# A change to a kernel

A Trainium2 kernel in Tile for eight cores. Each change is traced through the code before it is run; then its result is given, and at the end why.

## The inputs

From the reference program:

~~~python
D_MODEL = 1024
BATCH = 1
SEQ = 512
DEPTH = 2
HEAD_DIM = 64
BLK = 128
NEG = -1e30
RMS_EPS = 1e-6
FOX_HEADS = 8
DIL_HEADS = 8
DIL_BRANCHES = ((128, 1), (512, 4), (2048, 16))
MLA_HEADS = 8
MLA_Q_RANK = 384
MLA_KV_RANK = 256
MLA_NOPE = 64
MLA_ROPE = 32
MLA_V = 64
ROPE_THETA = 10000.0
SWA_Q_HEADS = 8
SWA_KV_HEADS = 2
SWA_WINDOW = 128
N_GROUPS = 4
EXPERTS_PER_GROUP = 8
N_EXPERTS = N_GROUPS * EXPERTS_PER_GROUP
EXPERT_TOPK = 2
D_EXPERT = 256
EVEN_SPLIT = [FOX_HEADS * HEAD_DIM] * 3 + [FOX_HEADS] + [DIL_HEADS * HEAD_DIM] * 3
EVEN_IN = sum(EVEN_SPLIT)
EVEN_MIX = (FOX_HEADS + DIL_HEADS) * HEAD_DIM
ODD_SPLIT = [MLA_Q_RANK, MLA_KV_RANK, MLA_ROPE, SWA_Q_HEADS * HEAD_DIM, SWA_KV_HEADS * HEAD_DIM, SWA_KV_HEADS * HEAD_DIM]
ODD_IN = sum(ODD_SPLIT)
ODD_MIX = MLA_HEADS * MLA_V + SWA_Q_HEADS * HEAD_DIM
N_EVEN = (DEPTH + 1) // 2
N_ODD = DEPTH // 2
kernel_name = "hybrid_fox_dilated_mla_swa_hmoe"
F32 = jnp.float32
~~~

The reference program's inputs, by name, type and shape, before any split over the cores:

~~~text
x: bfloat16 [1, 512, 1024]
attn_norm: bfloat16 [2, 1024]
ffn_norm: bfloat16 [2, 1024]
final_norm: bfloat16 [1024]
e_w_in: bfloat16 [1, 1024, 3080]
e_b_f: bfloat16 [1, 8]
e_w_out: bfloat16 [1, 1024, 1024]
o_w_in: bfloat16 [1, 1024, 1440]
o_q_norm: bfloat16 [1, 384]
o_kv_norm: bfloat16 [1, 256]
o_w_uq: bfloat16 [1, 384, 768]
o_w_ukv: bfloat16 [1, 256, 1024]
o_sinks: bfloat16 [1, 8]
o_w_out: bfloat16 [1, 1024, 1024]
moe_w_group: bfloat16 [2, 1024, 4]
moe_b_group: bfloat16 [2, 4]
moe_w_router: bfloat16 [2, 1024, 32]
moe_b_router: bfloat16 [2, 32]
moe_w_gate: bfloat16 [2, 4, 8, 1024, 256]
moe_w_up: bfloat16 [2, 4, 8, 1024, 256]
moe_w_down: bfloat16 [2, 4, 8, 256, 1024]
~~~

## The kernel

This version passes the check below.

~~~python
import numpy as np
import ml_dtypes
import concourse.bass as bass
from concourse import mybir
BF = mybir.dt.bfloat16
HF = mybir.dt.float16
F32 = mybir.dt.float32
U32 = mybir.dt.uint32
ACTF = mybir.ActivationFunctionType
ALU = mybir.AluOpType
AX = mybir.AxisListType
ALL8 = ("core_a", "core_b", "hbm")
GROUPS = [list(range(8))]
P = 128
CAP = 64
NEG = -1e30
EPS = 1e-6
QSC = 96.0 ** -0.5
def input_shard_spec():
    return {
        "e_b_f": (None, ALL8),
        "o_sinks": (None, ALL8),
        "o_w_uq": (None, None, ALL8),
        "o_w_ukv": (None, None, ALL8),
        "moe_w_gate": (None, ("core_a", "core_b"), "hbm", None, None),
        "moe_w_up": (None, ("core_a", "core_b"), "hbm", None, None),
        "moe_w_down": (None, ("core_a", "core_b"), "hbm", None, None),
    }
def _bf16_tables():
    q = np.arange(P)[:, None]
    k = np.arange(P)[None, :]
    cols = {}
    cols["ident"] = np.eye(P)
    cols["causal"] = np.where(k <= q, 0.0, NEG)
    hi, lo = [], []
    for d in (3, 2, 1, 0):
        dist = q - k + d * P
        n = (dist <= 128).astype(int) + (dist % 4 == 0) + (dist % 16 == 0)
        n = np.where(dist >= 0, n, 0)
        l = np.where(n > 0, np.log(np.maximum(n, 1).astype(np.float64)), NEG)
        h = l.astype(np.float32).astype(ml_dtypes.bfloat16).astype(np.float64)
        hi.append(h)
        lo.append(np.where(n > 0, l - h, 0.0))
    cols["thi"] = np.concatenate(hi, 1)
    cols["tlo"] = np.concatenate(lo, 1)
    band = []
    for d in (1, 0):
        dist = q - k + d * P
        band.append(np.where((dist >= 0) & (dist <= 127), 0.0, NEG))
    cols["band"] = np.concatenate(band, 1)
    cols["tri"] = (q <= k).astype(np.float32)
    cols["stri"] = (q < k).astype(np.float32)
    cols["ones"] = np.ones((P, P))
    e = np.zeros((P, 4, 64))
    for j in range(4):
        for p in range(P):
            e[p, j, j * 16 + p % 16] = 1.0
    cols["sel"] = e.reshape(P, 256)
    cols["iota1"] = np.broadcast_to(np.arange(1, CAP + 1), (P, CAP))
    off, parts, c = {}, [], 0
    for n, a in cols.items():
        off[n] = (c, a.shape[1])
        c += a.shape[1]
        parts.append(np.asarray(a, np.float32))
    return np.concatenate(parts, 1).astype(ml_dtypes.bfloat16), off
def _rope():
    inv = 10000.0 ** (-np.arange(0, 32, 2, dtype=np.float64) / 32)
    ang = np.arange(512)[:, None] * inv[None, :]
    return np.cos(ang), np.sin(ang)
def _f32_tables():
    cos, sin = _rope()
    cols = {}
    cols["identf"] = np.eye(P)
    cols["pair"] = (np.arange(P)[:, None] % 64 == np.arange(P)[None, :] % 64).astype(np.float32)
    qt = np.ones((P, 512))
    qt[64:80] = cos.T
    qt[80:96] = cos.T
    qt[96:112] = sin.T
    qt[112:128] = sin.T
    cols["ropeq"] = qt * QSC
    off, parts, c = {}, [], 0
    for n, a in cols.items():
        off[n] = (c, a.shape[1])
        c += a.shape[1]
        parts.append(np.asarray(a, np.float32))
    return np.concatenate(parts, 1).astype(np.float32), off
def _slope_rows():
    t = np.arange(512)
    r = np.zeros((8, 3, 512), np.float32)
    for h in range(8):
        s = 2.0 ** -(h + 1)
        r[h, 0] = s * (t // 256) * 256
        r[h, 1] = s * (t % 256)
    return r.astype(np.float16)
def kernel(tc, ins, outs):
    nc = tc.nc
    out = outs[0]
    pid = nc.sync.partition_id()
    cb_np, cbo = _bf16_tables()
    cf_np, cfo = _f32_tables()
    cos, sin = _rope()
    iou_d = nc.inline_tensor(np.ascontiguousarray(np.broadcast_to(np.arange(32), (64, 32))).astype(np.uint32), name="iotau")
    cb_d = nc.inline_tensor(cb_np, name="cbt")
    cf_d = nc.inline_tensor(cf_np, name="cft")
    slope_d = nc.inline_tensor(_slope_rows(), name="slopet")
    rk_d = nc.inline_tensor(np.concatenate([cos, cos, -sin, sin], 1).astype(np.float32), name="rkt")
    pos_np = (2.0 ** -(np.arange(8) + 1))[:, None, None] * (np.arange(4)[None, None, :] * P + np.arange(P)[None, :, None])
    idh_d = nc.inline_tensor(np.eye(P).astype(np.float16), name="identht")
    pos_d = nc.inline_tensor(pos_np.astype(np.float32), name="slopepos")
    x = ins["x"]
    from contextlib import ExitStack
    with ExitStack() as st:
        cp = st.enter_context(tc.sbuf_pool(name="cp", bufs=1))
        wp = st.enter_context(tc.sbuf_pool(name="wp", bufs=1))
        bp = st.enter_context(tc.sbuf_pool(name="bp", bufs=3))
        ap = st.enter_context(tc.sbuf_pool(name="ap", bufs=1))
        kp = st.enter_context(tc.sbuf_pool(name="kp", bufs=2))
        sp = st.enter_context(tc.sbuf_pool(name="sp", bufs=2))
        pp = st.enter_context(tc.psum_pool(name="pp", bufs=7))
        wmp = st.enter_context(tc.psum_pool(name="wmp", bufs=1))
        ET = mybir.EngineType
        st.enter_context(tc.manual_schedule(engines={ET.SP, ET.PE}))
        def ps(shape, dt=F32, name="ps"):
            return pp.tile(shape, dt, name=name, tag="ps")
        def warm(n, rhs):
            w = wmp.tile([P, 512], F32, name="warm", tag="warm")
            for _ in range(n):
                nc.tensor.matmul(w[:], lhsT=identh[:], rhs=rhs, start=True, stop=True)
        gate_n = [0]
        def sp_gate(src):
            d = nc.dram_tensor("gate%d" % gate_n[0], [1, 1], src.dtype)
            gate_n[0] += 1
            nc.sync.dma_start(out=d[:, :], in_=src)
        def big(shape, dt, name):
            return bp.tile(shape, dt, name=name, tag="big")
        pre = cp.tile([P, 8], F32, name="pre")
        nc.vector.memset(pre[:], 0.0)
        nc.scalar.activation(pre[:, 4:8], pre[:, 0:4], ACTF.Exp)
        xt = big([P, 4, 1024], BF, "xt")
        for i in range(4):
            nc.sync.dma_start(out=xt[:, i, :], in_=x[0, i * P:(i + 1) * P, :])
        identh = cp.tile([P, P], HF, name="identh")
        nc.scalar.dma_start(out=identh[:], in_=idh_d[:, :])
        g0b = cp.tile([P, 8], BF, name="g0b")
        nc.scalar.dma_start(out=g0b[:], in_=ins["attn_norm"][0].rearrange("(k p) -> p k", p=P))
        w0 = wp.tile([P, 8, 385], BF, name="w0", tag="w0")
        win = ins["e_w_in"][0]
        for c, base in ((4, 1024), (5, 2568), (6, 1536), (0, 0), (1, 1544), (2, 512), (3, 2056)):
            if c == 6:
                src = win[:, bass.ds(pid + base, 1)]
                dst = w0[:, :, 384:385]
            else:
                src = win[:, bass.ds(pid * 64 + base, 64)]
                dst = w0[:, :, c * 64:(c + 1) * 64]
            nc.sync.dma_start(out=dst, in_=src.rearrange("(k p) c -> p k c", p=P))
        bfb = cp.tile([P, 1], BF, name="bfb")
        nc.sync.dma_start(out=bfb[:], in_=ins["e_b_f"][0].partition_broadcast(P))
        cb = cp.tile([P, cb_np.shape[1]], BF, name="cb")
        nc.sync.dma_start(out=cb[:], in_=cb_d[:, :])
        cf = cp.tile([P, cf_np.shape[1]], F32, name="cf")
        def C(n, a=0, b=None):
            o, w = cbo[n]
            return cb[:, o + a:o + (w if b is None else b)]
        def CF(n):
            o, w = cfo[n]
            return cf[:, o:o + w]
        ident = C("ident")
        g0 = cp.tile([P, 8], F32, name="g0")
        nc.vector.tensor_copy(g0[:], g0b[:])
        xo = ap.tile([P, 512], BF, name="xo")
        for h in range(2):
            nc.sync.dma_start(out=xo[h * 64:(h + 1) * 64, :], in_=x[0, bass.ds(pid * 64, 64), h * 512:(h + 1) * 512])
        qa = [ap.tile([P, 512], HF, name="qa%d" % h) for h in range(2)]
        ka = [ap.tile([P, 512], HF, name="ka%d" % h) for h in range(2)]
        nc.vector.memset(qa[0][64:67, :], 16.0)
        nc.vector.memset(qa[1][64:67, :], 1.0)
        nc.sync.dma_start(out=ka[1][64:67, :], in_=slope_d[bass.ds(pid, 1), :, :].rearrange("a r t -> (a r) t"))
        wo_t = [wp.tile([P, 8, 1024], BF, name="wo%d" % l, tag="wo") for l in range(1)]
        def load_wo(wt, src):
            for hh in range(2):
                for half in range(2):
                    nc.sync.dma_start(
                        out=wt[half * 64:(half + 1) * 64, :, hh * 512:(hh + 1) * 512],
                        in_=src[half * 512:(half + 1) * 512, hh * 512:(hh + 1) * 512].rearrange("(r p) d -> p r d", p=64))
        load_wo(wo_t[0], ins["e_w_out"][0])
        def moe_small(l):
            wr_b = cp.tile([P, 8, 40], BF, name="wrb%d" % l)
            nc.gpsimd.memset(wr_b[:, :, 4:8], 0.0)
            nc.sync.dma_start(out=wr_b[:, :, 0:4], in_=ins["moe_w_group"][l].rearrange("(k p) c -> p k c", p=P))
            nc.sync.dma_start(out=wr_b[:, :, 8:40], in_=ins["moe_w_router"][l].rearrange("(k p) c -> p k c", p=P))
            gf = cp.tile([P, 8], BF, name="gf%d" % l)
            nc.sync.dma_start(out=gf[:], in_=ins["ffn_norm"][l].rearrange("(k p) -> p k", p=P))
            wr = cp.tile([P, 8, 40], F32, name="wr%d" % l)
            nc.gpsimd.tensor_tensor(out=wr[:], in0=wr_b[:], in1=gf[:].unsqueeze(2).to_broadcast([P, 8, 40]), op=ALU.mult)
            bb = cp.tile([64, 40], BF, name="bb%d" % l)
            nc.gpsimd.memset(bb[:, 4:8], -3e38)
            nc.sync.dma_start(out=bb[:, 0:4], in_=ins["moe_b_group"][l].partition_broadcast(64))
            nc.sync.dma_start(out=bb[:, 8:40], in_=ins["moe_b_router"][l].partition_broadcast(64))
            gf32 = cp.tile([P, 8], F32, name="gff%d" % l)
            nc.gpsimd.tensor_copy(gf32[:], gf[:])
            return wr, bb, gf32
        def gbc(src, name):
            g = cp.tile([P, 512], BF, name=name)
            for h in range(2):
                nc.sync.dma_start(out=g[h * 64:(h + 1) * 64, :], in_=src[h * 512:(h + 1) * 512].partition_broadcast(64))
            return g
        def expert_loads(l):
            res, up, down = [], [], []
            for e in range(4):
                t = [wp.tile([P, 8, 256], BF, name="wg%d_%d" % (l, e), tag="wg%d" % e),
                     wp.tile([P, 8, 256], BF, name="wu%d_%d" % (l, e), tag="wu%d" % e),
                     wp.tile([P, 2, 1024], BF, name="wd%d_%d" % (l, e), tag="wd%d" % e)]
                res.append(t)
                for n, dst, lst in (("moe_w_gate", t[0], up), ("moe_w_up", t[1], up), ("moe_w_down", t[2], down)):
                    lst.append(lambda n=n, dst=dst, e=e: nc.sync.dma_start(out=dst[:], in_=ins[n][l, 0, e].rearrange("(k p) f -> p k f", p=P)))
            return res, up, down
        ms = [moe_small(0)]
        nc.sync.dma_start(out=cf[:], in_=cf_d[:, :])
        iou = cp.tile([64, 32], U32, name="iou")
        nc.sync.dma_start(out=iou[:], in_=iou_d[:, :])
        e0, up0, down0 = expert_loads(0)
        ew = [e0]
        for f in up0:
            f()
        invn = cp.tile([P, 1], F32, name="invn")
        nc.gpsimd.memset(invn[0:64, :], 1.0 / 384)
        nc.gpsimd.memset(invn[64:128, :], 1.0 / 256)
        negh = cp.tile([P, 4], F32, name="negh")
        nc.gpsimd.memset(negh[:], -0.5)
        def pow_rsqrt(dst, src):
            nc.gpsimd.tensor_tensor(out=dst, in0=src, in1=negh[0:src.shape[0], 0:src.shape[-1]], op=ALU.pow)
        xs = big([P, 4, 1024], HF, "xs")
        warm(10, identh[:].unsqueeze(1).to_broadcast([P, 4, P]))
        ss = sp.tile([P, 4], F32, name="ss")
        rs = sp.tile([P, 4], F32, name="rs")
        for i in range(4):
            junk = kp.tile([P, 1024], BF, name="junk")
            if i % 2 == 0:
                nc.scalar.activation(junk[:], xt[:, i, :], ACTF.Square, accum_out=ss[:, i:i + 1])
            else:
                nc.vector.scalar_tensor_tensor(out=junk[:], in0=xt[:, i, :], scalar=1.0, in1=xt[:, i, :], op0=ALU.mult, op1=ALU.mult, accum_out=ss[:, i:i + 1])
            m = sp.tile([P, 1], F32, name="m")
            nc.vector.tensor_scalar(out=m[:], in0=ss[:, i:i + 1], scalar1=1.0 / 1024, scalar2=EPS, op0=ALU.mult, op1=ALU.add)
            pow_rsqrt(rs[:, i:i + 1], m[:])
            nc.vector.tensor_scalar_mul(xs[:, i, :], xt[:, i, :], rs[:, i:i + 1])
        hT = big([P, 8, 512], HF, "hT")
        for k in range(8):
            t = ps([P, 512], HF, "tp")
            for i in range(4):
                nc.tensor.transpose(t[:, i * P:(i + 1) * P], xs[:, i, k * P:(k + 1) * P], identh[:])
            if k % 2:
                nc.scalar.activation(hT[:, k, :], t[:], ACTF.Copy, scale=g0[:, k:k + 1])
            else:
                nc.vector.tensor_scalar_mul(hT[:, k, :], t[:], g0[:, k:k + 1])
        vt = ap.tile([P, 4, P], HF, name="vt")
        zt = sp.tile([P, 4], F32, name="zt")
        for i in range(4):
            v = ps([P, 129], F32, "v")
            for k in range(8):
                nc.tensor.matmul(v[:], lhsT=hT[:, k, i * P:(i + 1) * P], rhs=w0[:, k, 256:385], start=k == 0, stop=k == 7)
            nc.scalar.copy(vt[:, i, :], v[:, 0:128])
            nc.vector.tensor_scalar(out=zt[:, i:i + 1], in0=v[:, 128:129], scalar1=bfb[:], scalar2=None, op0=ALU.add)
        for t, (wc, dst) in enumerate(((0, qa), (128, ka))):
            q = ps([P, 512], F32, "qk")
            for k in range(8):
                nc.tensor.matmul(q[:], lhsT=w0[:, k, wc:wc + P], rhs=hT[:, k, :], start=k == 0, stop=k == 7)
            if t == 0:
                nc.vector.tensor_scalar_mul(dst[0][0:64, :], q[0:64, :], 0.125)
                nc.scalar.activation(dst[1][0:64, :], q[64:128, :], ACTF.Copy, scale=0.125)
            else:
                nc.vector.tensor_copy(dst[0][0:64, :], q[0:64, :])
                nc.scalar.copy(dst[1][0:64, :], q[64:128, :])
        az = sp.tile([P, 4], F32, name="az")
        nc.vector.scalar_tensor_tensor(out=az[:], in0=zt[:], scalar=-1.0, in1=zt[:], op0=ALU.mult, op1=ALU.min)
        ez = sp.tile([P, 4], F32, name="ez")
        nc.scalar.activation(ez[:], az[:], ACTF.Exp)
        lz = sp.tile([P, 4], F32, name="lz")
        nc.scalar.activation(lz[:], ez[:], ACTF.Ln, bias=1.0)
        nc.scalar.activation(pre[:, 4:8], lz[:], ACTF.Exp)
        mz = sp.tile([P, 4], F32, name="mz")
        nc.vector.tensor_scalar(out=mz[:], in0=zt[:], scalar1=-1.0, scalar2=0.0, op0=ALU.mult, op1=ALU.max)
        nlf = sp.tile([P, 4], F32, name="nlf")
        nc.vector.tensor_add(nlf[:], mz[:], lz[:])
        def split3(dst, src, n):
            r1 = sp.tile([P, 4], F32, name="r1")
            r2 = sp.tile([P, 4], F32, name="r2")
            nc.vector.tensor_copy(dst[:, :, 0], src)
            nc.vector.tensor_sub(r1[:, :n], src, dst[:, :, 0])
            nc.vector.tensor_copy(dst[:, :, 1], r1[:, :n])
            nc.vector.tensor_sub(r2[:, :n], r1[:, :n], dst[:, :, 1])
            nc.vector.tensor_copy(dst[:, :, 2], r2[:, :n])
        l3 = sp.tile([P, 4, 3], BF, name="l3")
        split3(l3, nlf[:], 4)
        def attend_all(jobs, OT, eng_of, hooks):
            n_jobs = len(jobs)
            st_ = [dict() for _ in jobs]
            def stage_s(t):
                J = jobs[t]
                i, j0 = J["i"], J["j0"]
                n = (i + 1 - j0) * P
                S = ps([P, 512], F32, "S")
                nc.tensor.matmul(S[:, :n], lhsT=J["Q"][0:J["kd"], i * P:(i + 1) * P], rhs=J["K"][0:J["kd"], j0 * P:(i + 1) * P], start=True, stop=True)
                for (m, a, b) in J["masks"]:
                    nc.tensor.matmul(S[:, a:b], lhsT=ident, rhs=m, start=False, stop=True, skip_group_check=True)
                st_[t]["S"], st_[t]["n"] = S, n
            def stage_max(t):
                J, S, n = jobs[t], st_[t]["S"], st_[t]["n"]
                nm = ap.tile([P, 1], F32, name="nm", bufs=4)
                nc.vector.tensor_reduce(out=nm[:], in_=S[:, :n], axis=AX.X, op=ALU.max, negate=True)
                if J["sink"] is not None:
                    nm2 = ap.tile([P, 1], F32, name="nm2", bufs=4)
                    nc.vector.tensor_scalar(out=nm2[:], in0=nm[:], scalar1=J["sink"][1], scalar2=None, op0=ALU.min)
                    nm = nm2
                st_[t]["nm"] = nm
            def stage_exp(t):
                J, S, n, nm = jobs[t], st_[t]["S"], st_[t]["n"], st_[t]["nm"]
                pb = ap.tile([P, 512], HF, name="pb", bufs=4)
                den = ap.tile([P, 2], F32, name="den", bufs=4)
                nc.scalar.activation(pb[:, :n], S[:, :n], ACTF.Exp, bias=nm[:], accum_out=den[:, 0:1])
                if J["sink"] is not None:
                    nc.scalar.activation(den[:, 1:2], J["sink"][0], ACTF.Exp, bias=nm[:])
                st_[t]["pb"], st_[t]["den"] = pb, den
            def stage_norm(t):
                J, den = jobs[t], st_[t]["den"]
                if J["sink"] is not None:
                    nc.vector.tensor_scalar(out=den[:, 0:1], in0=den[:, 0:1], scalar1=den[:, 1:2], scalar2=None, op0=ALU.add)
                rc = ap.tile([P, 1], F32, name="rc", bufs=4)
                nc.vector.reciprocal(rc[:], den[:, 0:1])
                st_[t]["rc"] = rc
            def stage_t(t):
                J, n, pb = jobs[t], st_[t]["n"], st_[t]["pb"]
                pt = ps([P, 512], HF, "pt")
                for j in range(n // P):
                    nc.tensor.transpose(pt[:, j * P:(j + 1) * P], pb[:, j * P:(j + 1) * P], identh[:])
                st_[t]["pt"] = pt
            def stage_cp(t):
                n, pt = st_[t]["n"], st_[t]["pt"]
                pts = ap.tile([P, 512], HF, name="pts", bufs=3)
                if eng_of(t):
                    nc.scalar.copy(pts[:, :n], pt[:, :n])
                else:
                    nc.vector.tensor_copy(pts[:, :n], pt[:, :n])
                st_[t]["pts"] = pts
            def stage_pv(t):
                J, n, pts = jobs[t], st_[t]["n"], st_[t]["pts"]
                o = ps([P, 64], F32, "o")
                nb = n // P
                for j in range(nb):
                    nc.tensor.matmul(o[:], lhsT=pts[:, j * P:(j + 1) * P], rhs=J["v"](j + J["j0"]), start=j == 0, stop=j == nb - 1)
                h = J["half"] * 64
                nc.vector.tensor_scalar_mul(ob[:, J["i"], h:h + 64], o[:], st_[t]["rc"][:])
            def stage_out(t):
                J = jobs[t]
                if not J["last"]:
                    return
                i = J["i"]
                ot = ps([P, P], HF, "ot")
                nc.tensor.transpose(ot[:], ob[:, i, :], identh[:])
                nc.scalar.copy(OT[:, i * P:(i + 1) * P], ot[:])
            ob = ap.tile([P, 4, P], HF, name="ob")
            Q0 = jobs[0]["Q"][:, :] if jobs[0]["kd"] == P else identh[:].unsqueeze(1).to_broadcast([P, 4, P])
            with tc.manual_schedule(engines={ET.DVE, ET.Activation}):
                ok = lambda t: 0 <= t < n_jobs
                ok = lambda t: 0 <= t < n_jobs
                for s_ in range(n_jobs + 4):
                    if ok(s_):
                        stage_s(s_)
                        stage_max(s_)
                        stage_exp(s_)
                    if ok(s_ - 2):
                        stage_norm(s_ - 2)
                        stage_t(s_ - 2)
                        stage_cp(s_ - 2)
                    if s_ in hooks:
                        hooks[s_]()
                    warm(1, Q0)
                    if ok(s_ - 3):
                        stage_pv(s_ - 3)
                    if ok(s_ - 4):
                        stage_out(s_ - 4)
        def a2a_o(OT):
            oall = ap.tile([P, 8, 64], HF, name="oall")
            with tc.collective(replica_groups=GROUPS, shared_outs=[oall[:]], sems=1) as cc:
                (r,) = cc.sems
                cc.remote_dma_broadcast_einops(oall[:], OT[:].rearrange("p (s u) -> p s u", s=8), remote_sem=r, rearrange="R p S u -> S p R u")
                cc.wait_inc(r, 16, acquire=[oall[:]])
            return oall
        def wout(oall, wt, res):
            y = ps([P, 512], F32, "wo")
            for r in range(8):
                for h in range(2):
                    nc.tensor.matmul(y[h * 64:(h + 1) * 64, :], lhsT=oall[:, r, :], rhs=wt[:, r, h * 512:(h + 1) * 512], start=r == 0, stop=r == 7)
            hn = ap.tile([P, 512], F32, name="hres", bufs=2)
            nc.vector.tensor_add(hn[:], y[:], res)
            return hn
        def rstd_of(h):
            junk = kp.tile([P, 512], BF, name="junk2", bufs=1)
            s1 = sp.tile([P, 1], F32, name="s1")
            nc.scalar.activation(junk[:], h[:], ACTF.Square, accum_out=s1[:])
            s2 = ps([P, 1], F32, "s2")
            nc.tensor.matmul(s2[:], lhsT=CF("pair"), rhs=s1[:], start=True, stop=True)
            m = sp.tile([P, 1], F32, name="m2")
            nc.vector.tensor_scalar(out=m[:], in0=s2[:], scalar1=1.0 / 1024, scalar2=EPS, op0=ALU.mult, op1=ALU.add)
            r = sp.tile([P, 1], F32, name="r2_")
            pow_rsqrt(r[:], m[:])
            return r
        def normed(h, g, dt, name):
            r = rstd_of(h)
            o = ap.tile([P, 512], dt, name=name)
            nc.vector.scalar_tensor_tensor(out=o[:], in0=h[:], scalar=r[:], in1=g[:], op0=ALU.mult, op1=ALU.mult)
            return o, r
        def moe_slots(l, hall, gat, gfn, pos, tags, nb, tagst, nbst, after_g):
            G0 = ap.tile([P, 4, 4, CAP], BF, name="G0")
            G = ap.tile([P, 4, 4, CAP], HF, name="G")
            GG = ap.tile([P, 4, 4, CAP], BF, name="GG")
            for j in range(4):
                nc.vector.tensor_tensor(out=G0[:, j], in0=C("iota1").unsqueeze(1).to_broadcast([P, 4, CAP]), in1=pos[:, j, :].unsqueeze(2).to_broadcast([P, 4, CAP]), op=ALU.is_equal)
                nc.scalar.activation(G[:, j], G0[:, j], ACTF.Copy, scale=gat[:, j, 4:5])
            for j in range(4):
                nc.gpsimd.tensor_tensor(out=GG[:, j], in0=G0[:, j], in1=gat[:, j, 0:4].unsqueeze(2).to_broadcast([P, 4, CAP]), op=ALU.mult)
            after_g()
            XT = ap.tile([P, 8, 4 * CAP], HF, name="XT")
            for k2 in range(4):
                xp = ps([P, 2, 256], F32, "xp")
                for kk in range(2):
                    k = k2 * 2 + kk
                    for j in range(4):
                        nc.tensor.matmul(xp[:, kk, :], lhsT=hall[:, (k // 4) * 4 + j, (k % 4) * P:(k % 4 + 1) * P],
                                         rhs=G[:, j].rearrange("p e s -> p (e s)"), start=j == 0, stop=j == 3)
                nc.vector.tensor_scalar_mul(XT[:, k2 * 2, :], xp[:, 0, :], gfn[:, k2 * 2:k2 * 2 + 1])
                nc.scalar.activation(XT[:, k2 * 2 + 1, :], xp[:, 1, :], ACTF.Copy, scale=gfn[:, k2 * 2 + 1:k2 * 2 + 2])
            aT = ap.tile([P, 2, 4, CAP], BF, name="aT")
            for ep in range(2):
                gp = ps([P, 2, 2, CAP], F32, "gp")
                up = ps([P, 2, 2, CAP], F32, "up")
                for e in range(2):
                    wg, wu, _ = ew[l][ep * 2 + e]
                    xe = lambda k: XT[:, k, (ep * 2 + e) * CAP:(ep * 2 + e + 1) * CAP]
                    grp = [(w, dst, m) for w, dst in ((wg, gp), (wu, up)) for m in range(2)]
                    seq = [(g, k) for g in grp for k in range(8)]
                    for (w, dst, m), k in seq:
                        nc.tensor.matmul(dst[:, m, e, :], lhsT=w[:, k, m * P:(m + 1) * P], rhs=xe(k), start=k == 0, stop=k == 7)
                th = kp.tile([P, 256], F32, name="th")
                gv = gp[:].rearrange("p m e s -> p (m e s)")
                nc.scalar.activation(th[:], gv, ACTF.Tanh, scale=0.5)
                a1 = kp.tile([P, 256], F32, name="a1")
                nc.vector.scalar_tensor_tensor(out=a1[:], in0=th[:], scalar=1.0, in1=gv, op0=ALU.add, op1=ALU.mult)
                nc.vector.tensor_tensor(out=aT[:, :, ep * 2:ep * 2 + 2, :].rearrange("p m e s -> p m (e s)"), in0=a1[:].rearrange("p (m c) -> p m c", m=2),
                                        in1=up[:].rearrange("p m e s -> p m (e s)"), op=ALU.mult)
            stp = ps([P, 2, 512], BF, "stp")
            for ep in range(2):
                for j in range(4):
                    nc.tensor.transpose(stp[:, ep, j * P:(j + 1) * P], GG[:, j, ep * 2:ep * 2 + 2, :].rearrange("p e s -> p (e s)"), ident)
            ST = ap.tile([P, 2, 512], BF, name="ST", tag=tagst, bufs=nbst)
            nc.scalar.copy(ST[:, 0, :], stp[:, 0, :])
            nc.vector.tensor_copy(ST[:, 1, :], stp[:, 1, :])
            Y = [ap.tile([P, 2, 512], BF, name="Y", tag=tags, bufs=nb) for _ in range(2)]
            for hh in range(2):
                for ep in range(2):
                    yp = ps([P, 512], F32, "yp")
                    for m in range(2):
                        for e in range(2):
                            nc.tensor.matmul(yp[e * 64:(e + 1) * 64, :], lhsT=aT[:, m, ep * 2 + e, :], rhs=ew[l][ep * 2 + e][2][:, m, hh * 512:(hh + 1) * 512], start=m == 0, stop=m == 1)
                    if ep:
                        nc.scalar.activation(Y[hh][:, ep, :], yp[:], ACTF.Copy, scale=0.5)
                    else:
                        nc.vector.tensor_scalar_mul(Y[hh][:, ep, :], yp[:], 0.5)
            return Y, ST
        def scatter(ST, Y, hh, j):
            sc = ps([P, 512], F32, "sc")
            for ep in range(2):
                nc.tensor.matmul(sc[:], lhsT=ST[:, ep, j * P:(j + 1) * P], rhs=Y[hh][:, ep, :], start=ep == 0, stop=ep == 1)
            return sc
        def moe(l, h1, after_hall, after_gat, after_rcv, n_warm=12):
            wr, bb, gfn = ms[l]
            hn = ap.tile([P, 512], BF, name="hn")
            nc.scalar.copy(hn[:], h1[:])
            tf = ps([P, 512], F32, "tf")
            for b in range(4):
                nc.tensor.transpose(tf[:, b * P:(b + 1) * P], h1[:, b * P:(b + 1) * P], CF("identf"))
            hall = big([P, 8, 512], BF, "hall")
            gat = ap.tile([P, 4, 5], F32, name="gat")
            gt = ap.tile([64, 8, 5], F32, name="gt")
            cst = ExitStack()
            cc = cst.enter_context(tc.collective(replica_groups=GROUPS, shared_outs=[hall[:], gat[:]], sems=2))
            cc.remote_dma_broadcast_einops(hall[:], hn[:], remote_sem=cc.sems[0], repeat="R (a p) f -> S (R p) a f", sizes=dict(p=16))
            r = rstd_of(h1)
            hf = ap.tile([P, 4, P], F32, name="hf")
            nc.vector.tensor_copy(hf[:, 0:2, :], tf[:, 0:256].rearrange("p (b c) -> p b c", b=2))
            nc.scalar.copy(hf[:, 2:4, :], tf[:, 256:512].rearrange("p (b c) -> p b c", b=2))
            lp = ps([64, 40], F32, "lp")
            for k in range(8):
                nc.tensor.matmul(lp[:], lhsT=hf[:, k % 4, (k // 4) * 64:(k // 4) * 64 + 64], rhs=wr[:, k, :], start=k == 0, stop=k == 7)
            warm(n_warm, hn[:])
            nc.gpsimd.tensor_copy(gt[:, :, 4:5], r[0:64, :].unsqueeze(2).to_broadcast([64, 8, 1]))
            lg = sp.tile([64, 40], F32, name="lg")
            nc.vector.scalar_tensor_tensor(out=lg[:], in0=lp[:], scalar=r[0:64, :], in1=bb[:], op0=ALU.mult, op1=ALU.add)
            gm = sp.tile([64, 8], F32, name="gm")
            gi = sp.tile([64, 8], U32, name="gi")
            nc.vector.max_with_indices(gm[:], gi[:], lg[:, 0:8])
            ng = sp.tile([64, 4], F32, name="ng")
            nc.vector.tensor_tensor(out=ng[:], in0=iou[0:64, 0:4], in1=gi[:, 0:1].to_broadcast([64, 4]), op=ALU.not_equal)
            lm = sp.tile([64, 4], F32, name="lm")
            nc.vector.tensor_scalar(out=lm[:], in0=lg[:, 0:4], scalar1=gm[:, 0:1], scalar2=None, op0=ALU.subtract)
            me = sp.tile([64, 32], F32, name="me")
            nc.vector.scalar_tensor_tensor(out=me[:].rearrange("p (g e) -> p g e", g=4), in0=ng[:].unsqueeze(2).to_broadcast([64, 4, 8]), scalar=NEG,
                                           in1=lg[:, 8:40].rearrange("p (g e) -> p g e", g=4), op0=ALU.mult, op1=ALU.add)
            eg = sp.tile([64, 4], F32, name="eg")
            gs = sp.tile([64, 1], F32, name="gs")
            nc.scalar.activation(eg[:], lm[:], ACTF.Exp, accum_out=gs[:])
            ev = sp.tile([64, 8], F32, name="ev")
            ei = sp.tile([64, 8], U32, name="ei")
            nc.vector.max_with_indices(ev[:], ei[:], me[:])
            ee = sp.tile([64, 1], F32, name="ee")
            nc.scalar.activation(ee[:], ev[:, 0:1], ACTF.Exp, scale=-1.0, bias=ev[:, 1:2])
            oh = sp.tile([64, 2, 32], F32, name="oh")
            nc.vector.tensor_tensor(out=oh[:], in0=iou[0:64, :].unsqueeze(1).to_broadcast([64, 2, 32]), in1=ei[:, 0:2].unsqueeze(2).to_broadcast([64, 2, 32]), op=ALU.is_equal)
            dn = sp.tile([64, 1], F32, name="dn")
            nc.vector.scalar_tensor_tensor(out=dn[:], in0=ee[:], scalar=1.0, in1=gs[:], op0=ALU.add, op1=ALU.mult)
            t2 = sp.tile([64, 32], F32, name="t2")
            nc.vector.scalar_tensor_tensor(out=t2[:], in0=oh[:, 1, :], scalar=ee[:], in1=oh[:, 0, :], op0=ALU.mult, op1=ALU.add)
            rd = sp.tile([64, 1], F32, name="rd")
            nc.vector.reciprocal(rd[:], dn[:])
            nc.vector.tensor_scalar(out=gt[:, :, 0:4], in0=t2[:].rearrange("p (s e) -> p s e", s=8), scalar1=rd[:], scalar2=None, op0=ALU.mult)
            cc.remote_dma_broadcast_einops(gat[:], gt[:].rearrange("p s e -> p (s e)"), remote_sem=cc.sems[1], rearrange="R (j p) (S e) -> S (R p) j e", sizes=dict(p=16, e=5))
            cc.wait_inc(cc.sems[1], 16, acquire=[gat[:]])
            cc.wait_inc(cc.sems[0], 16, acquire=[hall[:]])
            cst.close()
            after_gat(gat)
            A = sp.tile([P, 4, 4], BF, name="A")
            nc.vector.tensor_scalar(out=A[:], in0=gat[:, :, 0:4], scalar1=0.0, scalar2=None, op0=ALU.is_gt)
            cu = ps([P, 4, 4], F32, "cu")
            for j in range(4):
                for jj in range(j + 1):
                    nc.tensor.matmul(cu[:, j, :], lhsT=C("stri") if jj == j else C("ones"), rhs=A[:, jj, :], start=jj == 0, stop=jj == j)
            pos = sp.tile([P, 4, 4], HF, name="pos")
            nc.vector.scalar_tensor_tensor(out=pos[:], in0=cu[:], scalar=1.0, in1=A[:], op0=ALU.add, op1=ALU.mult)
            warm(3, hn[:])
            cn_ = ps([P, 4], F32, "cn_")
            for j in range(4):
                nc.tensor.matmul(cn_[:], lhsT=C("ones"), rhs=A[:, j, :], start=j == 0, stop=j == 3)
            mxc = sp.tile([P, 1], F32, name="mxc")
            mxi = sp.tile([P, 1], mybir.dt.int32, name="mxi")
            def count():
                nc.vector.tensor_reduce(out=mxc[:], in_=cn_[:], axis=AX.X, op=ALU.max)
                nc.vector.tensor_copy(mxi[:], mxc[:])
            Y, ST = moe_slots(l, hall, gat, gfn, pos, "Y", 2, "ST", 1, count)
            load = nc.values_load(mxi[0:1, 0:1], min_val=0, max_val=512)
            rcv = [ap.tile([P, 2, 512], BF, name="rcv", bufs=4) for _ in range(4)]
            ysb = [ap.tile([P, 2, 512], BF, name="ysb", bufs=4) for _ in range(4)]
            def send(q):
                cc.remote_dma_broadcast_einops(rcv[q][:], ysb[q][:], remote_sem=cc.sems[q], rearrange="R (S p) j f -> S (R p) j f", sizes=dict(p=16))
            with tc.collective(replica_groups=GROUPS, shared_outs=[t[:] for t in rcv], sems=4) as cc:
                with tc.If(load > CAP) as br:
                    yx = big([P, 4, 1024], BF, "yx")
                    nc.vector.memset(yx[:], 0.0)
                    with tc.For_i(0, 512 // CAP) as _:
                        Y2, ST2 = Y, ST
                        for hh in range(2):
                            for j in range(4):
                                sc = scatter(ST2, Y2, hh, j)
                                yv = yx[:, j, hh * 512:(hh + 1) * 512]
                                nc.vector.tensor_tensor(out=yv, in0=sc[:], in1=yv, op=ALU.add)
                        nc.vector.tensor_scalar(out=pos[:], in0=pos[:], scalar1=-float(CAP), scalar2=None, op0=ALU.add)
                    for q in range(4):
                        hh, jp = q // 2, q % 2
                        nc.vector.tensor_copy(ysb[q][:], yx[:, jp * 2:jp * 2 + 2, hh * 512:(hh + 1) * 512])
                        send(q)
                with br.Else():
                    for q in range(4):
                        hh, jp = q // 2, q % 2
                        for jj in range(2):
                            sc = scatter(ST, Y, hh, jp * 2 + jj)
                            if jj:
                                nc.scalar.copy(ysb[q][:, jj, :], sc[:])
                            else:
                                nc.vector.tensor_copy(ysb[q][:, jj, :], sc[:])
                        send(q)
                for q in range(4):
                    cc.wait_inc(cc.sems[q], 16, acquire=[rcv[q][:]])
            after_rcv(rcv)
            warm(4, rcv[0][:, 0, :])
            y = ps([P, 512], F32, "ysum")
            for q in range(4):
                hh, jp = q // 2, q % 2
                for jj in range(2):
                    j = jp * 2 + jj
                    nc.tensor.matmul(y[hh * 64:(hh + 1) * 64, :], lhsT=C("sel", j * 64, j * 64 + 64), rhs=rcv[q][:, jj, :], start=j == 0, stop=j == 3)
            warm(6, rcv[0][:, 0, :])
            h2 = ap.tile([P, 512], F32, name="hres", bufs=2)
            nc.vector.tensor_add(h2[:], y[:], h1[:])
            return h2
        OT = ap.tile([P, 512], HF, name="OT")
        hk = {}
        def hook0():
            hk["cps"] = ps([P, 4, 3], F32, "cps")
            for i in range(4):
                for j in range(i + 1):
                    nc.tensor.matmul(hk["cps"][:, i, :], lhsT=C("tri") if j == i else C("ones"), rhs=l3[:, j, :], start=j == 0, stop=j == i)
        def hook1():
            cn = sp.tile([P, 4], F32, name="cn")
            nc.vector.tensor_reduce(out=cn[:], in_=hk["cps"][:], axis=AX.X, op=ALU.add)
            hk["c3"] = sp.tile([P, 4, 3], BF, name="c3")
            split3(hk["c3"], cn[:], 4)
        def hook2():
            ct = ps([3, 512], BF, "ct")
            for i in range(4):
                nc.tensor.transpose(ct[:, i * P:(i + 1) * P], hk["c3"][:, i, :], ident)
            nc.vector.tensor_scalar_mul(ka[0][64:67, :], ct[:], 1.0 / 16)
        jobs = []
        for i in (3, 2, 1, 0):
            n = (i + 1) * P
            jobs.append(dict(i=i, j0=0, Q=qa[1], K=ka[1], kd=67, v=lambda j: vt[:, j, 64:128], half=1, last=False, sink=None,
                             masks=[(C("thi", (3 - i) * P), 0, n), (C("tlo", (3 - i) * P), 0, n)]))
        for i in (3, 2, 1, 0):
            jobs.append(dict(i=i, j0=0, Q=qa[0], K=ka[0], kd=67, v=lambda j: vt[:, j, 0:64], half=0, last=True, sink=None,
                             masks=[(C("causal"), i * P, (i + 1) * P)]))
        attend_all(jobs, OT, lambda t: t % 3 == 2, {0: hook0, 1: hook1, 2: hook2})
        warm(5, OT[:])
        oall = a2a_o(OT)
        wo1 = wp.tile([P, 8, 1024], BF, name="wo1_", tag="wo")
        wl = wp.tile([P, 8, 672], BF, name="wl")
        owin = ins["o_w_in"][0]
        ws = wp.tile([P, 8, 192], BF, name="ws")
        def load_ws():
            kvo = nc.sync.snap(nc.sync.snap(pid // 4) * 64)
            for c, off in ((0, pid * 64 + 672), (1, kvo + 1184), (2, kvo + 1312)):
                nc.sync.dma_start(out=ws[:, :, c * 64:(c + 1) * 64], in_=owin[:, bass.ds(off, 64)].rearrange("(k p) c -> p k c", p=P))
        def load_wl():
            nc.sync.dma_start(out=wl[:], in_=owin[:, 0:672].rearrange("(k p) c -> p k c", p=P))
        qs = ap.tile([P, 512], HF, name="qs")
        ks = ap.tile([P, 512], HF, name="ks")
        nc.gpsimd.memset(qs[64:67, :], 1.0)
        nc.sync.dma_start(out=ks[64:67, :], in_=slope_d[bass.ds(pid, 1), :, :].rearrange("a r t -> (a r) t"))
        L1 = {}
        def load_small1():
            uq = cp.tile([P, 3, 96], BF, name="uq")
            nc.sync.dma_start(out=uq[:], in_=ins["o_w_uq"][0].rearrange("(k p) c -> p k c", p=P))
            qnb = cp.tile([P, 3], BF, name="qnb")
            nc.sync.dma_start(out=qnb[:], in_=ins["o_q_norm"][0].rearrange("(k p) -> p k", p=P))
            ukv = cp.tile([P, 2, P], BF, name="ukv")
            nc.sync.dma_start(out=ukv[:], in_=ins["o_w_ukv"][0].rearrange("(k p) c -> p k c", p=P))
            kvb = cp.tile([P, 2], BF, name="kvb")
            nc.sync.dma_start(out=kvb[:], in_=ins["o_kv_norm"][0].rearrange("(k p) -> p k", p=P))
            qn = cp.tile([P, 3], F32, name="qn")
            kvn = cp.tile([P, 2], F32, name="kvn")
            nc.gpsimd.tensor_copy(qn[:], qnb[:])
            nc.gpsimd.tensor_copy(kvn[:], kvb[:])
            wuq = cp.tile([P, 3, P], HF, name="wuq")
            wkv = cp.tile([P, 2, P], HF, name="wkv")
            for k in range(3):
                nc.gpsimd.tensor_scalar(out=wuq[:, k, 0:96], in0=uq[:, k, :], scalar1=qn[:, k:k + 1], scalar2=None, op0=ALU.mult)
                nc.gpsimd.tensor_scalar(out=wuq[:, k, 96:112], in0=uq[:, k, 80:96], scalar1=qn[:, k:k + 1], scalar2=-1.0, op0=ALU.mult, op1=ALU.mult)
                nc.gpsimd.tensor_scalar(out=wuq[:, k, 112:128], in0=uq[:, k, 64:80], scalar1=qn[:, k:k + 1], scalar2=None, op0=ALU.mult)
            for k in range(2):
                nc.gpsimd.tensor_scalar(out=wkv[:, k, :], in0=ukv[:, k, :], scalar1=kvn[:, k:k + 1], scalar2=None, op0=ALU.mult)
            rk = cp.tile([P, 64], F32, name="rk")
            nc.sync.dma_start(out=rk[64:128, :], in_=rk_d[bass.ds(pid * 64, 64), :])
            snk = cp.tile([P, 1], BF, name="snk")
            nc.sync.dma_start(out=snk[:], in_=ins["o_sinks"][0].partition_broadcast(P))
            spos = cp.tile([P, 4], F32, name="spos")
            nc.sync.dma_start(out=spos[:], in_=pos_d[bass.ds(pid, 1), :, :].rearrange("a p i -> (a p) i"))
            snkf = cp.tile([P, 2, 4], F32, name="snkf")
            nc.gpsimd.tensor_tensor(out=snkf[:, 0, :], in0=spos[:], in1=snk[:].to_broadcast([P, 4]), op=ALU.add)
            nc.gpsimd.tensor_scalar(out=snkf[:, 1, :], in0=snkf[:, 0, :], scalar1=-1.0, scalar2=None, op0=ALU.mult)
            ms.append(moe_small(1))
            g1 = gbc(ins["attn_norm"][1], "g1")
            gfin = gbc(ins["final_norm"], "gfin")
            L1.update(locals())
        sp_gate(oall[0:1, 0, 0:1])
        load_ws()
        def g_gat0(t):
            sp_gate(t[0:1, 0, 0:1])
            for f in down0:
                f()
            load_wl()
            load_small1()
        later = []
        def issue(n):
            for _ in range(n):
                later.pop(0)()
        def nothing(t):
            pass
        def g_rcv0(r):
            e1, up1, down1 = expert_loads(1)
            ew.append(e1)
            sp_gate(r[3][0:1, 0, 0:1])
            later.extend(up1 + down1)
            issue(2)
        h1 = wout(oall, wo_t[0], xo[:])
        h2 = moe(0, h1, nothing, g_gat0, g_rcv0)
        uq, wuq, wkv, rk, snkf, g1, gfin = (L1[n] for n in ("uq", "wuq", "wkv", "rk", "snkf", "g1", "gfin"))
        hb, _ = normed(h2, g1, HF, "hb")
        tb = ps([P, 512], HF, "tb")
        for b in range(4):
            nc.tensor.transpose(tb[:, b * P:(b + 1) * P], hb[:, b * P:(b + 1) * P], identh[:])
        hbT = ap.tile([P, 4, P], HF, name="hbT")
        nc.vector.tensor_copy(hbT[:], tb[:].rearrange("p (b c) -> p b c", b=4))
        hTa = big([P, 8, 512], HF, "hTa")
        with tc.collective(replica_groups=GROUPS, shared_outs=[hTa[:]], sems=1) as cc:
            (rs_,) = cc.sems
            cc.remote_dma_broadcast_einops(hTa[:], hbT[:].rearrange("p b (h u) -> p (b h) u", h=2), remote_sem=rs_, repeat="R p c u -> S p c (R u)")
            cc.wait_inc(rs_, 16, acquire=[hTa[:]])
        sp_gate(hTa[0:1, 0, 0:1])
        issue(1)
        lat = ps([P, 512], F32, "lat")
        for k in range(8):
            lh = hbT[:, k % 4, (k // 4) * 64:(k // 4) * 64 + 64]
            nc.tensor.matmul(lat[0:64, 0:384], lhsT=lh, rhs=wl[:, k, 0:384], start=k == 0, stop=k == 7)
            nc.tensor.matmul(lat[64:128, 0:288], lhsT=lh, rhs=wl[:, k, 384:672], start=k == 0, stop=k == 7)
        hi = slice(64, 128)
        ln = ap.tile([P, 384], HF, name="ln")
        sl = sp.tile([P, 2], F32, name="sl")
        nc.gpsimd.memset(sl[hi, 1:2], 0.0)
        jl = kp.tile([P, 512], BF, name="junk2", bufs=1)
        nc.scalar.activation(jl[:, 0:256], lat[:, 0:256], ACTF.Square, accum_out=sl[:, 0:1])
        nc.scalar.activation(jl[0:64, 256:384], lat[0:64, 256:384], ACTF.Square, accum_out=sl[0:64, 1:2])
        ra = sp.tile([P, 32], F32, name="ra")
        rb = sp.tile([P, 32], F32, name="rb")
        nc.vector.tensor_tensor(out=ra[hi, :], in0=lat[hi, 256:288], in1=rk[hi, 0:32], op=ALU.mult)
        nc.vector.tensor_tensor(out=rb[hi, 0:16], in0=lat[hi, 272:288], in1=rk[hi, 32:48], op=ALU.mult)
        nc.vector.tensor_tensor(out=rb[hi, 16:32], in0=lat[hi, 256:272], in1=rk[hi, 48:64], op=ALU.mult)
        nc.gpsimd.memset(ln[hi, 256:320], 0.0)
        nc.vector.tensor_add(ln[hi, 320:352], ra[hi, :], rb[hi, :])
        nc.vector.tensor_add(ln[hi, 352:384], ra[hi, :], rb[hi, :])
        ml = sp.tile([P, 1], F32, name="ml")
        nc.vector.scalar_tensor_tensor(out=ml[:], in0=sl[:, 0:1], scalar=sl[:, 1:2], in1=invn[:], op0=ALU.add, op1=ALU.mult)
        nc.vector.tensor_scalar(out=ml[:], in0=ml[:], scalar1=EPS, scalar2=None, op0=ALU.add)
        rl = sp.tile([P, 1], F32, name="rl")
        pow_rsqrt(rl[:], ml[:])
        nc.vector.tensor_scalar_mul(ln[:, 0:256], lat[:, 0:256], rl[:])
        nc.vector.tensor_scalar_mul(ln[0:64, 256:384], lat[0:64, 256:384], rl[0:64, :])
        lt = ps([P, 3, P], HF, "lt")
        for b in range(3):
            nc.tensor.transpose(lt[:, b, :], ln[:, b * P:(b + 1) * P], identh[:])
        warm(4, hbT[:].rearrange("p b c -> p (b c)"))
        lts = ap.tile([P, 384], HF, name="lts")
        nc.vector.tensor_copy(lts[:], lt[:].rearrange("p b u -> p (b u)"))
        la = ap.tile([P, 6, 512], HF, name="la")
        with tc.collective(replica_groups=GROUPS, shared_outs=[la[:]], sems=1) as cc:
            (rs_,) = cc.sems
            cc.remote_dma_broadcast_einops(la[:], lts[:].rearrange("p (b u) -> p b u", b=6), remote_sem=rs_, repeat="R p b u -> S p b (R u)")
            cc.wait_inc(rs_, 16, acquire=[la[:]])
        sp_gate(la[0:1, 0, 0:1])
        load_wo(wo1, ins["o_w_out"][0])
        issue(3)
        hT4 = hTa[:]
        def hTk(k):
            return hT4[:, (k % 4) * 2 + k // 4, :]
        sq = ps([P, 512], F32, "sq")
        for k in range(8):
            nc.tensor.matmul(sq[:], lhsT=ws[:, k, 0:128], rhs=hTk(k), start=k == 0, stop=k == 7)
        nc.vector.tensor_scalar_mul(qs[0:64, :], sq[0:64, :], 0.125)
        nc.scalar.copy(ks[0:64, :], sq[64:128, :])
        vv = ap.tile([P, 4, P], HF, name="vv", tag="vt")
        v = ps([P, 4, 64], F32, "vs")
        for i in range(4):
            for k in range(8):
                nc.tensor.matmul(v[:, i, :], lhsT=hTk(k)[:, i * P:(i + 1) * P], rhs=ws[:, k, 128:192], start=k == 0, stop=k == 7)
        nc.vector.tensor_copy(vv[:, :, 64:128], v[:])
        OT1 = ap.tile([P, 512], HF, name="OT")
        qm = ap.tile([P, 512], HF, name="qm", tag="qa0")
        km = ap.tile([P, 512], HF, name="km", tag="ka0")
        jobs = []
        for i in (3, 2, 1, 0):
            mk, j0 = ([(C("band", 128, 256), 0, P)], 0) if i == 0 else ([(C("band"), 0, 2 * P)], i - 1)
            jobs.append(dict(i=i, j0=j0, Q=qs, K=ks, kd=67, v=lambda j: vv[:, j, 64:128], half=1, last=False, masks=mk,
                             sink=(snkf[:, 0, i:i + 1], snkf[:, 1, i:i + 1])))
        for i in (3, 2, 1, 0):
            jobs.append(dict(i=i, j0=0, Q=qm, K=km, kd=P, v=lambda j: vv[:, j, 0:64], half=0, last=True, sink=None,
                             masks=[(C("causal"), i * P, (i + 1) * P)]))
        def mla_q():
            pq = ps([P, 512], F32, "pq")
            for k in range(3):
                nc.tensor.matmul(pq[:], lhsT=wuq[:, k, :], rhs=la[:, 2 * k, :], start=k == 0, stop=k == 2)
            nc.vector.tensor_tensor(out=qm[:], in0=pq[:], in1=CF("ropeq"), op=ALU.mult)
        def mla_k():
            pk = ps([P, 512], F32, "pk")
            for k in range(2):
                nc.tensor.matmul(pk[0:64, :], lhsT=wkv[:, k, 0:64], rhs=la[:, 2 * k + 1, :], start=k == 0, stop=k == 1)
            nc.scalar.copy(km[0:64, :], pk[0:64, :])
            nc.gpsimd.tensor_copy(km[64:128, :], la[64:128, 5, :])
        def mla_v():
            v = ps([P, 4, 64], F32, "vs")
            for i in range(4):
                for k in range(2):
                    nc.tensor.matmul(v[:, i, :], lhsT=la[:, 2 * k + 1, i * P:(i + 1) * P], rhs=wkv[:, k, 64:128], start=k == 0, stop=k == 1)
            nc.scalar.copy(vv[:, :, 0:64], v[:])
        attend_all(jobs, OT1, lambda t: t % 3 == 2, {0: mla_q, 1: mla_k, 2: mla_v})
        warm(5, OT1[:])
        oall1 = a2a_o(OT1)
        sp_gate(oall1[0:1, 0, 0:1])
        issue(1)
        h3 = wout(oall1, wo1, h2[:])
        def g_gat1(t):
            sp_gate(t[0:1, 0, 0:1])
            issue(len(later))
        h4 = moe(1, h3, nothing, g_gat1, nothing)
        fo, _ = normed(h4, gfin, BF, "fo")
        fa = [big([P, 8, 256], BF, "fa%d" % c) for c in range(2)]
        with tc.collective(replica_groups=GROUPS, shared_outs=[t[:] for t in fa], sems=2) as cc:
            for c in range(2):
                cc.remote_dma_broadcast_einops(fa[c][:], fo[:, c * 256:(c + 1) * 256], remote_sem=cc.sems[c], repeat="R p f -> S p R f")
            for c in range(2):
                cc.wait_inc(cc.sems[c], 16, acquire=[fa[c][:]])
        for c in range(2):
            for h in range(2):
                eng = nc.scalar if h else nc.sync
                eng.dma_start(out=out[0].rearrange("(r u) d -> u r d", u=64)[:, :, h * 512 + c * 256:h * 512 + (c + 1) * 256], in_=fa[c][h * 64:(h + 1) * 64, :, :])
~~~

## The check

Each version is built for the chip and then run in the instruction-level simulator with its race detector on. The run must end, and the outputs must be finite and agree with the reference within bounds. A version can fail by a data race, a semaphore race, a deadlock, NaN or inf, wrong values, a read of memory that it has not written, or a refusal by the build. The simulator fills memory that was never written with NaN and refuses most reads of bytes that still belong to an earlier tile. Tile gives a tile its slot at its first write; tiles of one tag take their slots in the order in which the code first writes them, while other ready work may be reordered; a deadlock over slots is found when the kernel is built.

## Change 1, to the kernel above

~~~diff
--- before.py
+++ after.py
@@ -554,14 +554,16 @@
                 with tc.If(load > CAP) as br:
                     yx = big([P, 4, 1024], BF, "yx")
                     nc.vector.memset(yx[:], 0.0)
-                    with tc.For_i(0, 512 // CAP) as _:
-                        Y2, ST2 = Y, ST
+                    def add_round(Y, ST):
                         for hh in range(2):
                             for j in range(4):
-                                sc = scatter(ST2, Y2, hh, j)
+                                sc = scatter(ST, Y, hh, j)
                                 yv = yx[:, j, hh * 512:(hh + 1) * 512]
                                 nc.vector.tensor_tensor(out=yv, in0=sc[:], in1=yv, op=ALU.add)
+                    add_round(Y, ST)
+                    with tc.For_i(0, 512 // CAP - 1) as _:
                         nc.vector.tensor_scalar(out=pos[:], in0=pos[:], scalar1=-float(CAP), scalar2=None, op0=ALU.add)
+                        add_round(*moe_slots(l, hall, gat, gfn, pos, "Y", 2, "ST", 1, lambda: None))
                     for q in range(4):
                         hh, jp = q // 2, q % 2
                         nc.vector.tensor_copy(ysb[q][:], yx[:, jp * 2:jp * 2 + 2, hh * 512:(hh + 1) * 512])
~~~

### Trace

1. The single hunk sits in `moe`, in the `tc.If(load > CAP)` arm.
 - `add_round(Y, ST)` wraps the old body: `scatter`, then an add into `yx`.
 - It is called once before the loop on the outer `Y, ST`.
 - The loop falls from 8 trips to 7. Each trip lowers `pos` by 64, then calls `moe_slots(l, hall, gat, gfn, pos, "Y", 2, "ST", 1, lambda: None)`.
 - New tiles in the loop: `G0`, `G`, `GG`, `XT`, `aT` in `ap` (one slot each), `th` and `a1` in `kp`, PSUM tag `ps`, two tiles of tag `Y` (two slots) and one of tag `ST` (one slot).
 - The `Else` arm is untouched.

2. Arithmetic first. `CAP` is 64, so 512 // 64 - 1 = 7 trips. The first round matches positions 1..64 against `iota1`. Trip 0 sets `pos` to pos-64 and matches old 65..128; trip 3 matches 257..320; trip 6 subtracts 448 in all and matches 449..512. The maximum load of 512 is covered. Unrouted tokens have `pos` 0, go negative and never equal 1..64. `pos` is fp16, and integers down to -448 are exact there. The values are those wanted.

3. Are the names in the new call defined? `l`, `hall`, `gat`, `gfn`, `pos` are arguments or locals of `moe`, written before the branch. `ew[l]` was appended before `moe(l)`: `ew = [e0]` for layer 0, `ew.append(e1)` in `g_rcv0` for layer 1. `after_g()` receives a lambda that does nothing. The function returns `Y, ST`, and `*` unpacks them in the order `add_round(Y, ST)` takes. This closes.

4. Operand rules for the repeated body: `nc.gpsimd.tensor_tensor` for `GG` reads `G0` and `gat`, both SBUF, so the ban on GpSimd touching PSUM is kept. Matmul outputs are at most 512 fp32 columns; `stp` is [P, 2, 512] bf16, 2048 bytes, one bank. The new pos-dependent instructions are the same forms as the first call, with no new operand kind.

5. Do the one-slot tiles of `ap` block the loop? The outer `G0` is last read by `GG` and `G` in the first `moe_slots`; `G` by the `xp` matmuls; `GG` by the `stp` transposes; `XT` by the `gp`/`up` matmuls; `aT` by the `yp` matmuls. All of these precede the `If`, so those slots are free before the new tiles are first written. `hall` is now read inside the arm and holds one of three `big` slots, while `yx` takes another. The next `big` tile comes after the branch. No cycle here.

6. Now tag `ST`, `bufs=1`. The outer tile is written by `nc.scalar.copy(ST[:, 0, :], stp[:, 0, :])` in the first call and holds the only slot. Who reads it last? Not `add_round(Y, ST)`, which precedes the loop, but the `Else` arm: `sc = scatter(ST, Y, hh, jp * 2 + jj)`. That text follows the `If` arm in trace order, and a tile's release depends on all its accessors.

7. Trip 0 of the loop writes a new `ST` tile of the same tag through the same `nc.scalar.copy`. It needs the one slot. The outer `ST` is written before the branch and read in both arms, so its slot is freed only behind the whole `If`/`Else`; an `If` block is scheduled as a discrete unit, so that release cannot be moved in front of the loop. The new `ST` waits for a release that waits for the end of the block containing the new `ST`. The cycle is closed.

8. Tag `Y` has the same shape. `Y = [... for _ in range(2)]` fills both slots. `Y[0]` is read by `Else` for q = 0, 1 and `Y[1]` for q = 2, 3. The loop's new pair needs both slots before its first `nc.vector.tensor_scalar_mul(Y[hh][:, ep, :], ...)`. Neither is released by then.

9. Could mutual exclusion of the arms rescue it? At run time only one arm executes, so the bytes could be shared. But slots are allotted when the kernel is built, by accessors in the traced program, and no printed line releases `Y` or `ST` early in the `If` arm. Nor does a low run-time load help, since allocation covers both arms.

10. Weighing: values, names, operands and the other tags hold. The slot cycle on `ST` (and again on `Y`) is met in layer 0 at build time, ahead of any race or value check. The remaining doubt is whether the builder treats the two arms' accesses as exclusive. The forecast is a deadlock over slots found by the build.

Verdict before the run: it deadlocks (chance of passing: 10 in 100).

### Result

The version deadlocked.

~~~text
concourse.bass_interp.DeadlockException: Deadlock detected!
Tile ST_1348 (needed by I-1123, BassTileLoopBlock from kernel.py::564) is waiting for a slot of tag 'ST' (without tag= or offset=, a tile's tag is its name) of pool 'ap' (bufs=1); all of that tag's slots are held by ST_1035.
If the tiles on a line above must be live at the same time, raise bufs= for their tag or give some of them another tag.
Core 0, ins I-1409, InstTensorCopy from kernel.py::569 deadlocked waiting for instruction I-1380, InstTensorTensor from kernel.py::562 to complete in instruction I-1409
Core 0, ins I-1409, InstTensorCopy from kernel.py::569 deadlocked waiting for instruction I-1384, InstTensorTensor from kernel.py::562 to complete in instruction I-1409
Core 0, ins I-1410, InstRemoteDMABroadcastHostgenTriggerAnt from kernel.py::552 deadlocked waiting for instruction I-1409, InstTensorCopy from kernel.py::569 to complete in instruction I-1410
Core 0, ins I-1411, InstTensorCopy from kernel.py::569 deadlocked waiting for instruction I-1409, InstTensorCopy from kernel.py::569 to start in instruction I-1411
Core 0, ins I-1412, InstRemoteDMABroadcastHostgenTriggerAnt from kernel.py::552 deadlocked waiting for instruction I-1411, InstTensorCopy from kernel.py::569 to complete in instruction I-1412
Core 0, ins I-1412, InstRemoteDMABroadcastHostgenTriggerAnt from kernel.py::552 deadlocked waiting for instruction I-1410, InstRemoteDMABroadcastHostgenTriggerAnt from kernel.py::552 to start in instruction I-1412
~~~

## Trying a fix

Steps 6 and 7 found it: ST_1035 is the outer `ST`, read in both arms; ST_1348 is the copy inside the loop at line 564. Step 8's `Y` pair is the same slip. The `ysb` tag fits all three: four 2048-byte slots, first written by its own tiles after the loop.

~~~diff
--- before.py
+++ after.py
@@ -564,5 +564,5 @@
                     with tc.For_i(0, 512 // CAP - 1) as _:
                         nc.vector.tensor_scalar(out=pos[:], in0=pos[:], scalar1=-float(CAP), scalar2=None, op0=ALU.add)
-                        add_round(*moe_slots(l, hall, gat, gfn, pos, "Y", 2, "ST", 1, lambda: None))
+                        add_round(*moe_slots(l, hall, gat, gfn, pos, "ysb", 4, "ysb", 4, lambda: None))
                     for q in range(4):
                         hh, jp = q // 2, q % 2
~~~

The loop's three tiles no longer wait for the outer `Y` and `ST`. They need three of four `ysb` slots and end with the trip, before `ysb[0]` is written at line 569. The pool does not grow, which matters because SBUF looks nearly full. Remaining risks are layer 1 reusing slots whose layer 0 sends must finish, as `ysb` did already, and another fault in the loop that the deadlock hid. A pass is likely. Chance of passing: 82 in 100.

The patched version was refused by the build.

~~~text
AssertionError: incompatible tile allocation for ysb_1082 in control-flow merge
~~~

### A second try, on top of the first

The slot deadlock no longer shows; the first cause stands, but its patch fell short. The new message names ysb_1082 at a control-flow merge. Tiles `ysb[q]` are created before the branch and first written in both arms. In `Else` nothing else uses their tag, while in the `If` arm the three loop tiles went through it first, so `ysb` likely got other slots there; the arms must agree. The first try's `"ysb"` arguments set this off. The loop needs tags whose live tiles do not cross the merge after a first write in an arm. `kp` has two 2048-byte slots of tag `junk`, used only at the start, which suit the `Y` pair. `hf` in `ap` has one slot of 2048 bytes, last read by the `lp` matmuls before the branch, which suits `ST`.

~~~diff
--- before.py
+++ after.py
@@ -455,5 +455,5 @@
             nc.scalar.copy(ST[:, 0, :], stp[:, 0, :])
             nc.vector.tensor_copy(ST[:, 1, :], stp[:, 1, :])
-            Y = [ap.tile([P, 2, 512], BF, name="Y", tag=tags, bufs=nb) for _ in range(2)]
+            Y = [(kp if tags == "junk" else ap).tile([P, 2, 512], BF, name="Y", tag=tags, bufs=nb) for _ in range(2)]
             for hh in range(2):
                 for ep in range(2):
@@ -564,5 +564,5 @@
                     with tc.For_i(0, 512 // CAP - 1) as _:
                         nc.vector.tensor_scalar(out=pos[:], in0=pos[:], scalar1=-float(CAP), scalar2=None, op0=ALU.add)
-                        add_round(*moe_slots(l, hall, gat, gfn, pos, "ysb", 4, "ysb", 4, lambda: None))
+                        add_round(*moe_slots(l, hall, gat, gfn, pos, "junk", 2, "hf", 1, lambda: None))
                     for q in range(4):
                         hh, jp = q // 2, q % 2
~~~

Each trip now takes two `junk` slots and the `hf` slot, all free by then and all released before the next trip writes them. `ysb` is again the only user of its tag in either arm, so the merge should agree as it did in the passing kernel. Both counts match the tags' own, and every tile is 2048 bytes, so no pool grows. What remains is a fault in the arm that the build had not reached; a pass is likely. Chance of passing: 85 in 100.

The patched version passed the check.

The pass confirms that the cycle on `ST` and `Y` is gone and the arms merge; the patched version was not run on a chip. The patch cures the fault for the check and keeps all 7 added rounds. The pass does not show that their values are right: the kernel before the change also passes, though its `If` arm adds the first round eight times, so the check's inputs likely never take that arm. The message did not show which slots differed, so the slot order given for `ysb` remains likely. `moe_slots` now picks its pool by the string `"junk"`, which a later caller could miss. Neither hunk was tested alone.

## Why change 1 failed

The rule comes from the message: a new tile of a full tag waits for the old tile's release. Before the change the loop made no `Y` or `ST`, since `Y2, ST2 = Y, ST` reused the outer tiles. The message does not name the reader that holds the old `ST`; it is written before the branch and read in both arms, by `add_round(Y, ST)` and in `Else`. The first try showed a second rule: a tile first written in both arms needs an allocation on which the arms agree where they join.

On a chip. The build stops while the instructions are being ordered, so no program exists and nothing reaches a chip.

The trace in hindsight. The forecast of a deadlock over slots was right; steps 6 and 7 decided it.

Step 9 rested on unprinted builder behaviour, whether the arms count as exclusive. The result shows only that the old tile was not released for the loop. Step 8's second fault on `Y` is not in the message, which names only `ST`, the tag written first; as a separate fault it was not run. The patched version does not have it, since its loop pair lies in `junk`.

To carry over. When a helper that allocates tiles is called again inside a loop or an `If` arm, count the slots of each of its tags against every reader of the first call's tiles, including those in the `Else` arm behind the loop. When it is given other tags, and one of them belongs to tiles that are first written in both arms and still live at the join, see that both arms still give those tiles the same slots, or take another tag.
